# Two-layer hybrid attention, then a gated MLP and dilated attention

A Trainium2 kernel in Tile, and a series of changes to it. Each change is traced through the code, then its result is given.

The kernel keeps 256 tokens as two tiles of 128 rows and runs one Python generator per tile; `step` feeds both the same weight chunks, tile 1 one step (`LAG`) behind tile 0. `load` brings each chunk in as three or four pieces, called halves, by DMA into `raw`, and splits each half into a rounded `whi` and a remainder `wlo`, so that `proj` accumulates three matmuls per 128 rows of the contraction in one `pj` bank. `attend` computes scores for two heads per `s` bank, takes the row minimum of the negated scores and the exponential on the vector and scalar engines, transposes through `tp` and accumulates values in `o`. Modulation vectors come from `ada_piece`, partly called from `side` between steps. Tile adds the semaphores, and the slots of each pool tag limit how far loads and steps run ahead.

## The inputs

The reference program's inputs, by name, type and shape:

~~~text
x: float32 [1, 256, 1024]
c: float32 [1, 1024]
positions: int32 [1, 256]
norm_g: float32 [2, 1024]
w_ada: float32 [2, 1024, 3072]
b_ada: float32 [2, 3072]
w_in: float32 [2, 1024, 2976]
mla_q_norm_g: float32 [2, 256]
mla_w_uq: float32 [2, 256, 768]
mla_kv_norm_g: float32 [2, 128]
mla_w_ukv: float32 [2, 128, 1024]
mla_q_g: float32 [2, 96]
mla_k_g: float32 [2, 96]
moba_q_g: float32 [2, 64]
moba_k_g: float32 [2, 64]
w_out: float32 [2, 1024, 1024]
rel_bias: float32 [32, 8]
norm_pre_2: float32 [2, 1024]
norm_post_2: float32 [2, 1024]
a_w_in_2: float32 [1, 1024, 6144]
a_ln_g_2: float32 [1, 2048]
a_ln_b_2: float32 [1, 2048]
a_w_s_2: float32 [1, 8, 128, 128]
a_b_s_2: float32 [1, 8, 128]
a_w_out_2: float32 [1, 2048, 1024]
b_w_in_2: float32 [1, 1024, 10240]
b_w_out_2: float32 [1, 1024, 1024]
~~~

## The kernel

This version passes the check below.

~~~python
import math
from contextlib import ExitStack
import numpy as np
import concourse.bass as bass
import concourse.tile as tile
from concourse import mybir
from concourse._compat import with_exitstack
F32 = mybir.dt.float32
F32R = mybir.dt.float32r
I32 = mybir.dt.int32
AF = mybir.ActivationFunctionType
ALU = mybir.AluOpType
AX = mybir.AxisListType
P = 128
D = 1024
NEG = -1.0e30
LAG = 1
AHEAD = 1
MLA_S = 96.0 ** -0.5
BIG = 3.0e38
C_C, C_NG, C_BSH, C_BSC, C_NP, C_BS = 0, 8, 24, 40, 56, 72
C_BGQ, C_BGK, C_AGQ, C_AGK, N_COLS = 80, 82, 84, 86, 88
R_QN, R_KVN, R_GQ, R_GK, R_LAYER = 0, 256, 384, 416, 448
R_INV, N_ROWS = 896, 912
K_J, K_TRI, K_MASK, K_ROPE, N_CONST = 0, 128, 256, 1280, 1536
@with_exitstack
def tile_blocks(ctx: ExitStack, tc: tile.TileContext, a: dict, out: bass.AP):
    nc = tc.nc
    pool = lambda name, bufs, **kw: ctx.enter_context(tc.tile_pool(name=name, bufs=bufs, **kw))
    cp = pool("consts", 1)
    wp = pool("weights", 7)
    ap_ = pool("acts", 2)
    gp = pool("blocks", 33)
    sp = pool("small", 8)
    pp = pool("psum", 1, space=bass.MemoryType.PSUM)
    dp = pool("dram", 1, space=bass.MemoryType.DRAM)
    mm = nc.tensor.matmul
    V, S = nc.vector, nc.scalar
    def blk(shape=(P, 512), dt=F32, name="g", bufs=None):
        return gp.tile(list(shape), dt, name=name, tag="g2")
    def scr(shape, name="scr"):
        return ap_.tile(list(shape), F32, name=name, tag="scr4", bufs=2)
    def small(n, dt=F32, name="sm"):
        return sp.tile([P, n], dt, name=name, tag=f"s{n}", bufs=1 if n == 64 else 8)
    def psum(tag, shape=(P, 512), name=None):
        return pp.tile(list(shape), F32, name=name or tag, tag=tag, bufs={"pj": 3, "tp": 2, "s": 2, "o": 1}[tag])
    X = [cp.tile([P, D], F32, name=f"x{t}") for t in range(2)]
    cols = cp.tile([P, N_COLS], F32, name="cols")
    ident = cp.tile([P, P], F32, name="ident")
    kc = cp.tile([P, N_CONST], F32, name="kc")
    rows = cp.tile([P, N_ROWS], F32, name="rows")
    pos = cp.tile([P, 2], I32, name="pos")
    ones = cp.tile([P, P], F32, name="ones")
    relb = cp.tile([32, 8], F32, name="relb")
    oneh = cp.tile([32, 384], F32, name="oneh")
    mrow = cp.tile([8, 384], F32, name="mrow")
    def bcast(ap, n, off=0):
        return bass.AP(tensor=ap.tensor, offset=ap.offset + off, ap=[[0, P], [1, n]])
    nc.sync.dma_start(X[0], a["x"][0])
    nc.gpsimd.dma_start(ident, a["ident"])
    nc.gpsimd.dma_start(cols, a["cols"])
    nc.sync.dma_start(X[1], a["x"][1])
    nc.gpsimd.dma_start(pos, a["pos"])
    nc.gpsimd.dma_start(rows, bcast(a["rows"], N_ROWS))
    nc.gpsimd.dma_start(relb, a["relb"])
    nc.gpsimd.dma_start(oneh, a["oneh"])
    nc.gpsimd.dma_start(mrow, a["mrow"])
    nc.gpsimd.dma_start(kc, a["consts"])
    V.memset(ones, 1.0)
    tri = kc[:, K_TRI:K_TRI + P]
    masks = kc[:, K_MASK:K_MASK + 1024].rearrange("p (m k) -> p m k", m=4)
    rope2 = kc[:, K_ROPE:K_ROPE + 256].rearrange("p (t c d) -> p t c d", t=2, c=2)
    def rsqrt(dst, src, n, eps, extra=None):
        xx, w = small(n, name="rx"), small(n, name="rw")
        yi = small(n, I32, name="ry")
        y = yi.bitcast(F32)
        if extra is None:
            V.tensor_scalar(xx, src, eps, None, op0=ALU.add)
        else:
            V.tensor_scalar(xx, src, extra, eps, op0=ALU.add, op1=ALU.add)
        V.tensor_scalar(yi, xx.bitcast(I32), 1, None, op0=ALU.logical_shift_right)
        V.tensor_scalar(yi, yi, -1.0, float(0x5F3759DF), op0=ALU.mult, op1=ALU.add)
        for it in range(3):
            V.tensor_tensor(w, y, y, op=ALU.mult)
            V.scalar_tensor_tensor(w, w, -0.5, xx, op0=ALU.mult, op1=ALU.mult)
            V.scalar_tensor_tensor(dst if it == 2 else y, w, 1.5, y, op0=ALU.add, op1=ALU.mult)
    def split(ps, shape, tag, hi=None, lo=None):
        hi = gp.tile(list(shape), F32R, name="hi", tag="g2")
        lo = gp.tile(list(shape), F32R, name="lo", tag="g2")
        S.copy(hi, ps)
        V.tensor_tensor(lo, ps, hi, op=ALU.subtract)
        return hi, lo
    cs = cp.tile([P, 8], F32, name="cs")
    th = small(8, name="ct")
    S.activation(th, cols[:, C_C:C_C + 8], AF.Tanh, scale=0.5)
    V.scalar_tensor_tensor(cs, th, 1.0, cols[:, C_C:C_C + 8], op0=ALU.add, op1=ALU.mult)
    V.tensor_scalar(cs, cs, 0.5, None, op0=ALU.mult)
    modA = [cp.tile([P, 8], F32, name=f"moda{l}") for l in range(2)]
    modB = [cp.tile([P, 8], F32, name=f"modb{l}") for l in range(2)]
    bsc1 = cp.tile([P, 16], F32, name="bsc1")
    V.tensor_scalar(bsc1, cols[:, C_BSC:C_BSC + 16], 1.0, None, op0=ALU.add)
    gate = {}
    def ada_piece(l, i):
        acc = ap_.tile([P, 256], F32, name="acc", tag="acc", bufs=2)
        for k in range(8):
            if k % 4 == 0:
                raw = wp.tile([P, 4, 256], F32, name="ada", tag="raw", bufs=3)
                nc.sync.dma_start(raw, a["w_ada"][l, i, k // 4].rearrange("p (k n) -> p k n", k=4))
            if k == 0:
                V.tensor_scalar(acc, raw[:, 0, :], cs[:, 0:1], None, op0=ALU.mult)
            else:
                V.scalar_tensor_tensor(acc, raw[:, k % 4, :], cs[:, k:k + 1], acc, op0=ALU.mult, op1=ALU.add)
        ps = psum("tp", name="adaps")
        if i < 8:
            mm(ps[:, 0:1], acc[:, 0:P], ones[:, 0:1], start=True, stop=True)
            mm(ps[:, 1:2], acc[:, P:256], ones[:, 0:1], start=True, stop=True)
            c = l * 8 + i
            V.tensor_scalar(modB[l][:, i:i + 1], ps[:, 0:1], cols[:, C_BSH + c:C_BSH + c + 1], None, op0=ALU.add)
            V.scalar_tensor_tensor(modA[l][:, i:i + 1], ps[:, 1:2], bsc1[:, c:c + 1],
                                   cols[:, C_NG + c:C_NG + c + 1], op0=ALU.add, op1=ALU.mult)
        else:
            if i == 8:
                gate[l] = ap_.tile([P, D], F32, name="gate", tag="row4", bufs=2)
                nc.gpsimd.dma_start(gate[l], bcast(a["b_gate"], D, l * D))
            mm(ps[:, :256], ones, acc, start=True, stop=True)
            g = gate[l][:, (i - 8) * 256:(i - 7) * 256]
            V.tensor_tensor(g, ps[:, :256], g, op=ALU.add)
    rt = cp.tile([P, 2, 2, 2, 2, 32], F32, name="rt")
    def rope_tables():
        n = 32
        f = lambda nm: small(n, name=nm).rearrange("p (t d) -> p t d", t=2)
        pf, ang, k, r, ab = (f(x) for x in ("pf", "ang", "kk", "rr", "ab"))
        inv = rows[:, R_INV:R_INV + 16][:, None, :].to_broadcast([P, 2, 16])
        p2 = small(2, name="p2")
        V.tensor_copy(p2, pos)
        V.tensor_tensor(ang, p2[:, :, None].to_broadcast([P, 2, 16]), inv, op=ALU.mult)
        magic = 12582912.0
        V.tensor_scalar(k, ang, float(np.float32(0.5 / math.pi)), magic, op0=ALU.mult, op1=ALU.add)
        V.tensor_scalar(k, k, -magic, None, op0=ALU.add)
        rest = 2.0 * math.pi
        parts = []
        for _ in range(4):
            m = 2.0 ** (math.floor(math.log2(rest)) - 6)
            part = math.floor(rest / m) * m
            parts.append(part)
            rest -= part
        parts.append(rest)
        src = ang
        for part in parts:
            V.scalar_tensor_tensor(r, k, -part, src, op0=ALU.mult, op1=ALU.add)
            src = r
        pi = float(np.nextafter(np.float32(math.pi), np.float32(0)))
        sc = small(64, name="sc").rearrange("p (c t d) -> p c t d", c=2, t=2)
        V.tensor_scalar(sc[:, 1], r, pi, -pi, op0=ALU.min, op1=ALU.max)
        V.scalar_tensor_tensor(ab, sc[:, 1], -1.0, sc[:, 1], op0=ALU.mult, op1=ALU.max)
        V.tensor_scalar(sc[:, 0], ab, -1.0, 0.5 * math.pi, op0=ALU.mult, op1=ALU.add)
        S.activation(sc, sc, AF.Sin)
        for l in range(2):
            for j, off in enumerate((R_GQ, R_GK)):
                g = rows[:, l * R_LAYER + off:l * R_LAYER + off + 32]
                for t in range(2):
                    for h in range(2):
                        V.tensor_tensor(rt[:, l, t, j, 0, 16 * h:16 * h + 16], sc[:, 0, t], g[:, 16 * h:16 * h + 16], op=ALU.mult)
                        V.tensor_tensor(rt[:, l, t, j, 1, 16 * h:16 * h + 16], sc[:, 1, t], g[:, 16 - 16 * h:32 - 16 * h], op=ALU.mult)
    def rope(dst, src, C, Sn, nh, half):
        w = 2 * half
        t = scr((P, nh, w), name="rpt")
        u = scr((P, nh, w), name="rpu")
        V.tensor_tensor(t, src, C[:, None, :].to_broadcast([P, nh, w]), op=ALU.mult)
        V.tensor_tensor(u[:, :, :half], src[:, :, half:], Sn[:, None, :half].to_broadcast([P, nh, half]), op=ALU.mult)
        V.tensor_tensor(u[:, :, half:], src[:, :, :half], Sn[:, None, half:].to_broadcast([P, nh, half]), op=ALU.mult)
        V.tensor_tensor(dst[:, :, :half], t[:, :, :half], u[:, :, :half], op=ALU.subtract)
        V.tensor_tensor(dst[:, :, half:], t[:, :, half:], u[:, :, half:], op=ALU.add)
    bias = cp.tile([P, 8, 256], F32, name="bias", tag="bw")
    def build_bias():
        ps = psum("tp", name="relps")
        mm(ps[:8, :384], relb, oneh, start=True, stop=True)
        r = ap_.tile([8, 384], F32, name="relr", tag="acc", bufs=2)
        V.tensor_tensor(r, ps[:8, :384], mrow, op=ALU.add)
        d = dp.tile([8, 384], F32, name="reld")
        nc.gpsimd.dma_start(d, r)
        J = kc[:, K_J:K_J + P]
        for i in range(4):
            hk = blk((P, 2, 256), name="hk")
            nc.gpsimd.dma_start(hk, bass.AP(tensor=d.tensor, offset=d.offset + 768 * i, ap=[[1, P], [384, 2], [1, 256]]))
            ps = psum("tp", name="relb2")
            mm(ps, J, hk, start=True, stop=True)
            S.copy(bias[:, 2 * i:2 * i + 2, :], ps.rearrange("p (h k) -> p h k", h=2))
    def halves(name):
        if name[0] == "h":
            l, c = int(name[1]), name[2:]
            if c == "lat":
                return [(a["w_lat"][l, j], 2, 416) for j in range(4)]
            if c == "up":
                return [(a["w_uqn"][l], 2, 512), (a["w_uqr"][l], 2, 256), (a["w_ukv"][l], 1, 1024)]
            if c[0] == "c":
                return [(a["w_in"][l, int(c[1]), j], 2, 512) for j in range(4)]
            return [(a["w_out"][l, int(c[1]), j], 2, 512) for j in range(4)]
        kind, c = name[:2], int(name[2:])
        if kind == "ao":
            return [(a["a_out"][c % 2, 4 * (c // 2) + j], 2, 512) for j in range(4)]
        return [(a[{"ai": "a_in", "bi": "b_in", "bo": "b_out"}[kind]][c, j], 2, 512) for j in range(4)]
    def load(name):
        res = []
        for src, k, n in halves(name):
            raw = wp.tile([P, k, n], F32, name="raw", tag="raw", bufs=3)
            nc.sync.dma_start(raw, src.rearrange("p (k n) -> p k n", k=k))
            hi = wp.tile([P, k, n], F32R, name="whi", tag="whi")
            lo = wp.tile([P, k, n], F32R, name="wlo", tag="wlo")
            S.copy(hi, raw)
            V.tensor_tensor(lo, raw, hi, op=ALU.subtract)
            res.append((hi, lo, k))
        return res
    def proj(xs, W, n, tag="pj", c0=0, name="pj"):
        ps = psum(tag, name=name)
        kt = 0
        last = len(xs) - 1
        for hi, lo, k in W:
            for j in range(k):
                xh, xl = xs[kt]
                mm(ps[:, :n], xh, hi[:, j, c0:c0 + n], start=kt == 0, stop=False)
                mm(ps[:, :n], xh, lo[:, j, c0:c0 + n], start=False, stop=False)
                mm(ps[:, :n], xl, hi[:, j, c0:c0 + n], start=False, stop=kt == last)
                kt += 1
        return ps
    def norm_T(t, A, B):
        xn = scr((P, D), name="xn")
        ms, r = small(1, name="ms"), small(1, name="r")
        S.activation(xn, X[t], AF.Square, scale=1.0 / 32.0, accum_out=ms)
        rsqrt(r, ms, 1, 1e-6)
        V.tensor_scalar(xn, X[t], r, None, op0=ALU.mult)
        res = []
        for b in range(2):
            ps = psum("tp", (P, 4, P), name="xt")
            h = blk((P, 4, P), name="h32")
            for j in range(4):
                nc.tensor.transpose(ps[:, j, :], xn[:, (4 * b + j) * P:(4 * b + j + 1) * P], ident)
            for j in range(4):
                k = 4 * b + j
                if B is None:
                    if j % 2:
                        V.tensor_scalar(h[:, j, :], ps[:, j, :], A[:, k:k + 1], None, op0=ALU.mult)
                    else:
                        S.activation(h[:, j, :], ps[:, j, :], AF.Copy, scale=A[:, k:k + 1])
                elif j % 2:
                    V.tensor_scalar(h[:, j, :], ps[:, j, :], A[:, k:k + 1], B[:, k:k + 1], op0=ALU.mult, op1=ALU.add)
                else:
                    S.activation(h[:, j, :], ps[:, j, :], AF.Identity, scale=A[:, k:k + 1], bias=B[:, k:k + 1])
            hi, lo = split(h, (P, 4, P), "h")
            res += [(hi[:, j, :], lo[:, j, :]) for j in range(4)]
        return res
    def trans_split(src, n):
        ps = psum("tp", (P, n, P), name="yt")
        for j in range(n):
            nc.tensor.transpose(ps[:, j, :], src[:, j * P:(j + 1) * P], ident)
        hi, lo = split(ps, (P, n, P), "y")
        return [(hi[:, j, :], lo[:, j, :]) for j in range(n)]
    def attend(t, qT, kT, v, mask, scale, nm, sm):
        nb = t + 1
        o = psum("o", (P, 8, 64), name="o")
        for i, hs in enumerate(((0, 2), (1, 3), (4, 6), (5, 7))):
            s = psum("s", (P, 2, 256), name="s")
            e = ap_.tile([P, 2, 256], F32, name="e", tag="e", bufs=2)
            for u in range(2):
                for b in range(nb):
                    mm(s[:, u, b * P:(b + 1) * P], qT(hs[u]), kT[b](hs[u]), start=True, stop=True)
            for u in range(2):
                h = hs[u]
                m = mask(h) if t else mask(h)[:, P:]
                w = nb * P
                V.tensor_tensor_reduce(out=e[:, u, :w], in0=s[:, u, :w], in1=m, scale=scale(h), scalar=BIG,
                                       op0=ALU.add, op1=ALU.min, accum_out=nm[:, h:h + 1])
                S.activation(e[:, u, :w], e[:, u, :w], AF.Exp, bias=nm[:, h:h + 1], scale=-1.0,
                             accum_out=sm[:, h:h + 1])
            pt = psum("tp", (P, 2, 2, P), name="pt")
            for u in range(2):
                for b in range(nb):
                    nc.tensor.transpose(pt[:, u, b, :], e[:, u, b * P:(b + 1) * P], ident)
            pT = ap_.tile([P, 2, 2, P], F32, name="pT", tag="pT", bufs=2)
            if i % 2:
                V.tensor_copy(pT[:, :, :nb, :], pt[:, :, :nb, :])
            else:
                S.copy(pT[:, :, :nb, :], pt[:, :, :nb, :])
            for u in range(2):
                for b in range(nb):
                    mm(o[:, hs[u], :], pT[:, u, b, :], v[b][:, hs[u], :], start=b == 0, stop=b == nb - 1)
        return o
    def h3(x, n=8):
        return x.rearrange("p (h d) -> p h d", h=n)
    def bc(x, d):
        return x[:, :, None].to_broadcast([P, 8, d])
    KV = {}
    def hybrid(l, t):
        xs = norm_T(t, modA[l], modB[l])
        rw = lambda off, n: rows[:, l * R_LAYER + off:l * R_LAYER + off + n]
        W = yield f"h{l}lat"
        ps = proj(xs, W, 416)
        junk = scr((P, 256), name="junk")
        ms, r = small(2, name="ms2"), small(2, name="r2")
        krs = small(1, name="krs")
        S.activation(junk, ps[:, :256], AF.Square, scale=1.0 / 16.0, accum_out=ms[:, 0:1])
        S.activation(junk[:, :P], ps[:, 256:384], AF.Square, scale=128.0 ** -0.5, accum_out=ms[:, 1:2])
        S.activation(junk[:, :32], ps[:, 384:416], AF.Square, scale=MLA_S, accum_out=krs)
        rsqrt(r, ms, 2, 1e-6)
        lat = scr((P, 384), name="lat")
        V.scalar_tensor_tensor(lat[:, :256], ps[:, :256], r[:, 0:1], rw(R_QN, 256), op0=ALU.mult, op1=ALU.mult)
        V.scalar_tensor_tensor(lat[:, 256:], ps[:, 256:384], r[:, 1:2], rw(R_KVN, P), op0=ALU.mult, op1=ALU.mult)
        kr = sp.tile([P, 1, 32], F32, name="kr", tag="kr", bufs=3)
        rope(kr, ps[:, None, 384:416], rt[:, l, t, 1, 0], rt[:, l, t, 1, 1], 1, 16)
        lt = trans_split(lat, 3)
        W = yield f"h{l}c0"
        ps = proj(xs, W, 512)
        bq = moba_head(ps, l, 64.0 ** -0.5)
        qTb = headT(bq, colscale=gqkb[:, l:l + 1])
        W = yield f"h{l}up"
        ukv = W[2:]
        psn = proj(lt[:2], W[:1], 512, name="qn")
        psr = proj(lt[:2], W[1:2], 256, name="qr")
        sq = scr((P, 8, 96), name="sq")
        msq, rq, nrq = small(8, name="msq"), small(8, name="rq"), small(8, name="nrq")
        S.activation(sq[:, :, :64], h3(psn), AF.Square, scale=MLA_S)
        S.activation(sq[:, :, 64:], h3(psr[:, :256]), AF.Square, scale=MLA_S)
        V.tensor_reduce(msq, sq, axis=AX.X, op=ALU.add)
        rsqrt(rq, msq, 8, 1e-6)
        V.tensor_scalar(nrq, rq, -MLA_S, None, op0=ALU.mult)
        q = ap_.tile([P, 8, 96], F32, name="q", tag="qk3", bufs=2)
        S.copy(q[:, :, :64], h3(psn))
        rope(q[:, :, 64:], h3(psr[:, :256]), rt[:, l, t, 0, 0], rt[:, l, t, 0, 1], 8, 16)
        qTa = []
        for b in range(2):
            pt = psum("tp", (P, 4, P), name="qt")
            for j in range(4):
                nc.tensor.transpose(pt[:96, j, :], q[:, 4 * b + j, :], ident)
            qt = blk((P, 4, P), name="qT")
            S.activation(qt[:96], pt[:96], AF.Copy, scale=gqka[:96, l:l + 1])
            qTa.append(qt)
        psk = proj(lt[2:], ukv, 512, c0=0, name="kn")
        sq = scr((P, 8, 64), name="sqk")
        msk, rk = small(8, name="msk"), small(8, name="rk")
        S.activation(sq, h3(psk), AF.Square, scale=MLA_S)
        V.tensor_reduce(msk, sq, axis=AX.X, op=ALU.add)
        rsqrt(rk, msk, 8, 1e-6, extra=krs)
        k = ap_.tile([P, 8, 96], F32, name="k", tag="qk3", bufs=2)
        V.tensor_tensor(k[:, :, :64], h3(psk), bc(rk, 64), op=ALU.mult)
        V.tensor_tensor(k[:, :, 64:], kr.to_broadcast([P, 8, 32]), bc(rk, 32), op=ALU.mult)
        psv = proj(lt[2:], ukv, 512, c0=512, name="vv")
        va = blk((P, 8, 64), name="va")
        S.copy(va, h3(psv))
        kTa = []
        for b in range(2):
            pt = psum("tp", (P, 4, P), name="kt")
            for j in range(4):
                nc.tensor.transpose(pt[:96, j, :], k[:, 4 * b + j, :], ident)
            kt = blk((P, 4, P), name="kT")
            V.tensor_copy(kt[:96], pt[:96])
            kTa.append(kt)
        KV[l, "a", t] = (lambda h: kTa[h // 4][:96, h % 4, :], va)
        kv = [KV[l, "a", b] for b in range(t + 1)]
        nm, sma = small(8, name="nm"), small(8, name="sma")
        oa = attend(t, lambda h: qTa[h // 4][:96, h % 4, :], [x[0] for x in kv], [x[1] for x in kv],
                    lambda h: masks[:, 0, :], lambda h: nrq[:, h:h + 1], nm, sma)
        oan = finish(oa, sma)
        W = yield f"h{l}c1"
        ps = proj(xs, W, 512)
        bk = moba_head(ps, l, 1.0)
        kTb = headT(bk)
        W = yield f"h{l}c2"
        ps = proj(xs, W, 512)
        vb = blk((P, 8, 64), name="vb")
        S.copy(vb, h3(ps))
        pair = lambda T: lambda h: T[64 * (h % 2):64 * (h % 2) + 64, h // 2, :]
        KV[l, "b", t] = (pair(kTb), vb)
        kv = [KV[l, "b", b] for b in range(t + 1)]
        nm, smb = small(8, name="nm"), small(8, name="smb")
        ob = attend(t, pair(qTb), [x[0] for x in kv], [x[1] for x in kv],
                    lambda h: bias[:, h, :], lambda h: -1.0, nm, smb)
        obn = finish(ob, smb)
        ys = []
        for c, on in ((3, oan), (4, obn)):
            W = yield f"h{l}c{c}"
            ps = proj(xs, W, 512)
            zz = silu2(ps)
            V.tensor_tensor(zz, zz, on.rearrange("p h d -> p (h d)"), op=ALU.mult)
            ys += trans_split(zz, 4)
        for c in range(2):
            W = yield f"h{l}o{c}"
            ps = proj(ys, W, 512)
            u = blk(name="res")
            V.tensor_tensor(u, ps, gate[l][:, c * 512:(c + 1) * 512], op=ALU.mult)
            xc = X[t][:, c * 512:(c + 1) * 512]
            V.tensor_tensor(xc, xc, u, op=ALU.add)
    gqkb = cp.tile([P, 2], F32, name="gqkb")
    gqka = cp.tile([P, 2], F32, name="gqka")
    V.tensor_tensor(gqkb, cols[:, C_BGQ:C_BGQ + 2], cols[:, C_BGK:C_BGK + 2], op=ALU.mult)
    V.tensor_tensor(gqka, cols[:, C_AGQ:C_AGQ + 2], cols[:, C_AGK:C_AGK + 2], op=ALU.mult)
    def moba_head(ps, l, scale):
        sq = scr((P, 8, 64), name="sqb")
        ms, r = small(8, name="msb"), small(8, name="rb")
        S.activation(sq, h3(ps), AF.Square, scale=0.125)
        V.tensor_reduce(ms, sq, axis=AX.X, op=ALU.add)
        rsqrt(r, ms, 8, 1e-6)
        if scale != 1.0:
            V.tensor_scalar(r, r, scale, None, op0=ALU.mult)
        x = blk((P, 8, 64), name="bh")
        V.tensor_tensor(x, h3(ps), bc(r, 64), op=ALU.mult)
        return x
    def headT(x, colscale=None):
        pt = psum("tp", (P, 4, P), name="ht")
        xf = x.rearrange("p h d -> p (h d)")
        for j in range(4):
            nc.tensor.transpose(pt[:, j, :], xf[:, j * P:(j + 1) * P], ident)
        T = blk((P, 4, P), name="hT")
        if colscale is not None:
            S.activation(T, pt, AF.Copy, scale=colscale)
        else:
            V.tensor_copy(T, pt)
        return T
    def finish(o, sm):
        r = small(8, name="ro")
        V.tensor_scalar(r, sm, 2.0, None, op0=ALU.mult)
        V.reciprocal(r, r)
        on = blk((P, 8, 64), name="on")
        V.tensor_tensor(on, o, bc(r, 64), op=ALU.mult)
        return on
    def silu2(ps):
        tt = blk(name="th")
        S.activation(tt, ps, AF.Tanh, scale=0.5)
        V.scalar_tensor_tensor(tt, tt, 1.0, ps, op0=ALU.add, op1=ALU.mult)
        return tt
    def post(t, ys, row, final):
        ms, r = small(2, name="msp"), small(1, name="rp")
        for c in range(2):
            junk = scr((P, 512), name="junk")
            S.activation(junk, ys[c], AF.Square, scale=1.0 / 32.0, accum_out=ms[:, c:c + 1])
        rsqrt(r, ms[:, 0:1], 1, 1e-6, extra=ms[:, 1:2])
        for c in range(2):
            u = blk(name="res")
            V.scalar_tensor_tensor(u, ys[c], r, row[:, c * 512:(c + 1) * 512], op0=ALU.mult, op1=ALU.mult)
            xc = X[t][:, c * 512:(c + 1) * 512]
            V.tensor_tensor(xc, xc, u, op=ALU.add)
            if final:
                nc.sync.dma_start(out[t, :, c * 512:(c + 1) * 512], xc)
    second = {}
    def load_second():
        wsT = cp.tile([P, 8, P], F32, name="wsT", tag="bw")
        nc.gpsimd.dma_start(wsT, a["w_s"].rearrange("p (g t) -> p g t", g=8))
        V.tensor_tensor(wsT, wsT, tri[:, None, :].to_broadcast([P, 8, P]), op=ALU.mult)
        second["wsT"] = wsT
        for i, nm in enumerate(("lng", "lnb")):
            r = []
            for j in range(4):
                x = blk(name=nm)
                nc.gpsimd.dma_start(x, bcast(a["ln"], 512, i * 2048 + j * 512))
                r.append(x)
            second[nm] = r
        load_post(0)
    def load_post(i):
        x = ap_.tile([P, D], F32, name="postrow", tag="row4", bufs=2)
        nc.gpsimd.dma_start(x, bcast(a["post"], D, i * D))
        second["post", i] = x
    def gmlp(t):
        xs = norm_T(t, cols[:, C_NP:C_NP + 8], None)
        st = sp.tile([P, 4, 6], F32, name="st", tag="st", bufs=2)
        vs = []
        for c in range(4):
            W = yield f"ai{c}"
            ps = proj(xs, W, 512)
            v = blk(name="gv")
            S.activation(v, ps, AF.Gelu)
            V.bn_stats(st[:, c, :], v)
            vs.append(v)
        mv, r = small(2, name="mv"), small(1, name="rv")
        V.bn_aggr(mv, st.rearrange("p c s -> p (c s)"))
        rsqrt(r, mv[:, 1:2], 1, 1e-5)
        for c in range(4):
            V.tensor_scalar(vs[c], vs[c], mv[:, 0:1], r, op0=ALU.subtract, op1=ALU.mult)
            V.tensor_tensor(vs[c], vs[c], second["lng"][c], op=ALU.mult)
            V.tensor_tensor(vs[c], vs[c], second["lnb"][c], op=ALU.add)
        ys = []
        for c in range(4):
            W = yield f"ai{4 + 2 * c}"
            ps = proj(xs, W, 512)
            u = blk(name="gu")
            S.activation(u, ps, AF.Gelu)
            sv = psum("s", (P, 2, 256), name="sv")
            for j in range(2):
                g = 2 * c + j
                mm(sv[:, j, :], second["wsT"][:, g, :], vs[c][:, j * 256:(j + 1) * 256], start=True, stop=True)
                uj = u[:, j * 256:(j + 1) * 256]
                V.scalar_tensor_tensor(uj, sv[:, j, :], cols[:, C_BS + g:C_BS + g + 1], uj, op0=ALU.add, op1=ALU.mult)
            W = yield f"ai{5 + 2 * c}"
            ps = proj(xs, W, 512)
            zz = silu2(ps)
            V.scalar_tensor_tensor(zz, zz, 0.5, u, op0=ALU.mult, op1=ALU.mult)
            ys += trans_split(zz, 4)
            if c == 1:
                part = []
                for n in range(2):
                    W = yield f"ao{n}"
                    ps = proj(ys, W, 512)
                    part.append(blk(name="part"))
                    S.copy(part[n], ps)
                ys = []
        for n in range(2):
            W = yield f"ao{2 + n}"
            ps = proj(ys, W, 512)
            V.tensor_tensor(part[n], part[n], ps, op=ALU.add)
        post(t, part, second["post", 0], False)
    def dilated(t):
        xs = norm_T(t, cols[:, C_NP + 8:C_NP + 16], None)
        C, Sn = rope2[:, t, 0], rope2[:, t, 1]
        pair = lambda T: lambda h: T[64 * (h % 2):64 * (h % 2) + 64, h // 2, :]
        outs = []
        for hh in range(2):
            nm, sm = small(24, name="nmd"), small(24, name="smd")
            og = []
            for g in range(3):
                T = []
                for j in range(2):
                    W = yield f"bi{hh * 9 + g * 3 + j}"
                    ps = proj(xs, W, 512)
                    x = blk((P, 8, 64), name="dh")
                    rope(x, h3(ps), C, Sn, 8, 32)
                    T.append(headT(x))
                W = yield f"bi{hh * 9 + g * 3 + 2}"
                ps = proj(xs, W, 512)
                v = blk((P, 8, 64), name="dv")
                S.copy(v, h3(ps))
                KV["d", hh, g, t] = (pair(T[1]), v)
                kv = [KV["d", hh, g, b] for b in range(t + 1)]
                o = attend(t, pair(T[0]), [x[0] for x in kv], [x[1] for x in kv],
                           lambda h, g=g: masks[:, 1 + g, :], lambda h: -0.125, nm[:, 8 * g:8 * g + 8],
                           sm[:, 8 * g:8 * g + 8])
                od = blk((P, 8, 64), name="od")
                S.copy(od, o)
                og.append(od)
            mn, w, den = small(8, name="mn"), small(24, name="wd"), small(8, name="den")
            V.tensor_tensor(mn, nm[:, 0:8], nm[:, 8:16], op=ALU.min)
            V.tensor_tensor(mn, mn, nm[:, 16:24], op=ALU.min)
            w3 = w.rearrange("p (g h) -> p g h", g=3)
            V.tensor_tensor(w3, mn[:, None, :].to_broadcast([P, 3, 8]), nm.rearrange("p (g h) -> p g h", g=3), op=ALU.subtract)
            S.activation(w, w, AF.Exp)
            ws = small(24, name="wsd")
            V.tensor_tensor(ws, w, sm, op=ALU.mult)
            V.tensor_reduce(den, ws.rearrange("p (g h) -> p h g", g=3), axis=AX.X, op=ALU.add)
            V.tensor_scalar(den, den, 2.0, None, op0=ALU.mult)
            V.reciprocal(den, den)
            V.tensor_tensor(w3, w3, den[:, None, :].to_broadcast([P, 3, 8]), op=ALU.mult)
            for g in range(3):
                V.tensor_tensor(og[g], og[g], bc(w[:, 8 * g:8 * g + 8], 64), op=ALU.mult)
            V.tensor_tensor(og[0], og[0], og[1], op=ALU.add)
            V.tensor_tensor(og[0], og[0], og[2], op=ALU.add)
            outs.append(og[0])
        ys = []
        for hh in range(2):
            W = yield f"bi{18 + hh}"
            ps = proj(xs, W, 512)
            zz = silu2(ps)
            V.tensor_tensor(zz, zz, outs[hh].rearrange("p h d -> p (h d)"), op=ALU.mult)
            ys += trans_split(zz, 4)
        res = []
        for n in range(2):
            W = yield f"bo{n}"
            res.append(proj(ys, W, 512))
        post(t, res, second["post", 1], True)
    order = []
    for l in range(2):
        order += [f"h{l}{c}" for c in ("lat", "c0", "up", "c1", "c2", "c3", "c4", "o0", "o1")]
    order += [f"ai{c}" for c in range(8)] + ["ao0", "ao1"] + [f"ai{c}" for c in range(8, 12)] + ["ao2", "ao3"]
    order += [f"bi{c}" for c in range(20)] + ["bo0", "bo1"]
    side = {}
    for i in range(4):
        side.setdefault(1 + i, []).append(lambda i=i: ada_piece(0, 8 + i))
    for i in range(12):
        side.setdefault(2 + i // 2, []).append(lambda i=i: ada_piece(1, i))
    side.setdefault(0, []).append(build_bias)
    side.setdefault(12, []).append(load_second)
    side.setdefault(26, []).append(lambda: load_post(1))
    def run(t):
        for l in range(2):
            yield from hybrid(l, t)
        yield from gmlp(t)
        yield from dilated(t)
    rope_tables()
    for i in range(8):
        ada_piece(0, i)
    loaded = {}
    nxt = [0]
    def loads_to(i):
        while nxt[0] <= min(i, len(order) - 1):
            loaded[order[nxt[0]]] = load(order[nxt[0]])
            nxt[0] += 1
    loads_to(0)
    gens = [run(0), run(1)]
    asked = [next(gens[0]), next(gens[1])]
    def step(t, i):
        assert asked[t] == order[i], (asked[t], order[i])
        try:
            asked[t] = gens[t].send(loaded[order[i]])
        except StopIteration:
            asked[t] = None
    for i in range(len(order) + LAG):
        loads_to(i + AHEAD)
        for f in side.get(i, []):
            f()
        if i < len(order):
            step(0, i)
        if i >= LAG:
            step(1, i - LAG)
def _bucket(n):
    n = np.maximum(n, 0)
    nf = np.maximum(n, 1).astype(np.float32)
    large = 16 + (np.log(nf / np.float32(16)) / np.float32(math.log(256.0)) * np.float32(16)).astype(np.int32)
    return np.where(n < 16, n, np.minimum(large, 31))
def _constants():
    f = np.float32
    i, j = np.arange(128)[:, None], np.arange(256)[None, :]
    dist = 128 + i - j
    causal = np.where((j >= 128) & (dist < 0), NEG, 0.0)
    m = [causal]
    for window, dil in ((128, 1), (256, 4), (256, 16)):
        ok = (dist >= 0) & (dist <= window) & (dist % dil == 0)
        m.append(np.where(ok, 0.0, NEG))
    inv = (1.0 / (f(10000.0) ** (np.arange(0, 64, 2, dtype=f) / f(64)))).astype(f)
    ang = np.arange(256, dtype=f)[:, None] * inv[None, :]
    cos, sin = np.cos(ang).astype(f), np.sin(ang).astype(f)
    tab = np.stack([np.concatenate([cos, cos], 1), np.concatenate([sin, sin], 1)], 1).reshape(2, 128, 2, 64)
    tri = (np.arange(128)[:, None] <= np.arange(128)[None, :]).astype(f)
    consts = np.concatenate([np.eye(128)[::-1], tri] + m + [tab.transpose(1, 0, 2, 3).reshape(128, 256)], 1).astype(f)
    d = 255 - np.arange(384)
    oneh = np.zeros((32, 384), f)
    ok = (d >= 0)
    oneh[_bucket(d)[ok], np.arange(384)[ok]] = 1.0
    mrow = np.broadcast_to(np.where(ok, 0.0, NEG).astype(f), (8, 384))
    half = 16
    inv1 = (f(10000.0) ** (-np.arange(0, half, dtype=f) / f(half))).astype(f)
    return {"consts": consts, "ident": np.eye(128, dtype=f), "oneh": oneh, "mrow": mrow}, inv1
def _layout(i):
    c = np.ascontiguousarray
    col = lambda v: v.reshape(-1, 128).T
    one = np.ones(64, np.float32)
    consts, inv1 = _constants()
    L = range(2)
    def tiles(w, cols, nh, k):
        kk, n = w.shape
        return c(w.reshape(nh, k, 128, n // cols, cols).transpose(3, 0, 2, 1, 4).reshape(n // cols, nh, 128, k * cols))
    w_in = i["w_in"]
    lat, w_uqn, w_uqr, w_ukv, ada, w_rest, w_out = [], [], [], [], [], [], []
    for l in L:
        w = w_in[l]
        lat.append(tiles(w[:, :416], 416, 4, 2)[0])
        rest = np.concatenate([w[:, 928:2464], w[:, 416:928], w[:, 2464:2976]], 1)
        w_rest.append(tiles(rest, 512, 4, 2))
        u = i["mla_w_uq"][l].reshape(256, 8, 96)
        w_uqn.append(tiles(u[:, :, :64].reshape(256, 512), 512, 1, 2)[0, 0])
        w_uqr.append(tiles(u[:, :, 64:].reshape(256, 256), 256, 1, 2)[0, 0])
        u = i["mla_w_ukv"][l].reshape(128, 8, 128)
        w_ukv.append(np.concatenate([u[:, :, :64].reshape(128, 512), u[:, :, 64:].reshape(128, 512)], 1))
        w = i["w_ada"][l].reshape(8, 128, 3, 1024).transpose(1, 0, 2, 3)
        pieces = [np.concatenate([w[:, :, 0, j * 128:(j + 1) * 128], w[:, :, 1, j * 128:(j + 1) * 128]], 2) for j in range(8)]
        pieces += [w[:, :, 2, j * 256:(j + 1) * 256] for j in range(4)]
        ada.append(np.stack([p.reshape(128, 2, 1024).transpose(1, 0, 2) for p in pieces]))
        w_out.append(tiles(i["w_out"][l], 512, 4, 2))
    wa = i["a_w_in_2"][0]
    ch = [wa[:, 2048 + 512 * j:2560 + 512 * j] for j in range(4)]
    for j in range(4):
        ch += [wa[:, 512 * j:512 * (j + 1)], wa[:, 4096 + 512 * j:4608 + 512 * j]]
    wb = i["b_w_in_2"][0]
    bch = [wb[:, g * 3072 + j * 1024 + hh * 512:][:, :512] for hh in range(2) for g in range(3) for j in range(3)]
    bch += [wb[:, 9216:9728], wb[:, 9728:10240]]
    b = i["b_ada"]
    colsp = [col(i["c"][0])] + [col(i["norm_g"][l]) for l in L] + [col(b[l, :1024]) for l in L]
    colsp += [col(b[l, 1024:2048]) for l in L] + [col(i["norm_pre_2"][l]) for l in L] + [i["a_b_s_2"][0].T]
    for n in ("moba_q_g", "moba_k_g"):
        colsp += [np.concatenate([i[n][l], i[n][l]])[:, None] for l in L]
    for n in ("mla_q_g", "mla_k_g"):
        colsp += [np.concatenate([i[n][l][:64], one])[:, None] for l in L]
    rws = []
    for l in L:
        rws += [i["mla_q_norm_g"][l], i["mla_kv_norm_g"][l], i["mla_q_g"][l][64:], i["mla_k_g"][l][64:]]
    arrays = {
        "x": i["x"].reshape(2, 128, 1024),
        "pos": i["positions"].reshape(2, 128).T,
        "cols": np.concatenate(colsp, 1),
        "rows": np.concatenate(rws + [inv1]),
        "relb": i["rel_bias"],
        "b_gate": b[:, 2048:],
        "w_ada": np.stack(ada),
        "w_lat": np.stack(lat),
        "w_in": np.stack(w_rest),
        "w_uqn": np.stack(w_uqn),
        "w_uqr": np.stack(w_uqr),
        "w_ukv": np.stack(w_ukv),
        "w_out": np.stack(w_out),
        "a_in": tiles(np.concatenate(ch, 1), 512, 4, 2),
        "a_out": tiles(i["a_w_out_2"][0], 512, 8, 2),
        "b_in": tiles(np.concatenate(bch, 1), 512, 4, 2),
        "b_out": tiles(i["b_w_out_2"][0], 512, 4, 2),
        "w_s": i["a_w_s_2"][0].transpose(2, 0, 1).reshape(128, 1024),
        "ln": np.stack([i["a_ln_g_2"][0], i["a_ln_b_2"][0]]),
        "post": i["norm_post_2"],
    }
    arrays.update(consts)
    return {k: c(v) for k, v in arrays.items()}
def kernel(**inputs):
    import concourse.bacc as _bacc
    from concourse.bass_utils import run_bass_kernel_spmd as _run
    arrays = _layout({k: np.asarray(v) for k, v in inputs.items()})
    nc = _bacc.Bacc("TRN2", target_bir_lowering=False, num_devices=1)
    feeds, aps = {}, {}
    for name, v in arrays.items():
        feeds[f"in_{name}_dram"] = v
        aps[name] = nc.dram_tensor(f"in_{name}_dram", v.shape, mybir.dt.from_np(v.dtype), kind="ExternalInput").ap()
    out = nc.dram_tensor("out_0_dram", (2, 128, 1024), F32, kind="ExternalOutput").ap()
    with tile.TileContext(nc) as tc:
        tile_blocks(tc, aps, out)
    r = _run(nc, [feeds], core_ids=[0])
    return r.results[0]["out_0_dram"].reshape(1, 256, 1024)
~~~

## The check

Each version is built for the chip and then run in the instruction-level simulator with its race detector on. The run must end, and the outputs must be finite and agree with the reference within bounds. A version can fail by a data race (a PSUM bank conflict among them), a semaphore race, a deadlock, NaN or inf, wrong values, a read of memory that it has not written, or a refusal by the build. The simulator fills memory that was never written with NaN and refuses most reads of bytes that still belong to an earlier tile. Tile gives a tile its slot at its first write; tiles of one tag take their slots in the order in which the code first writes them, while other ready work may be reordered; a deadlock over slots is found when the kernel is built.

## Change 1, to the kernel above

~~~diff
--- before.py
+++ after.py
@@ -255,17 +255,17 @@
             nc.tensor.transpose(ps[:, j, :], src[:, j * P:(j + 1) * P], ident)
         hi, lo = split(ps, (P, n, P), "y")
         return [(hi[:, j, :], lo[:, j, :]) for j in range(n)]
-    def attend(t, qT, kT, v, mask, scale, nm, sm):
+    def attend(t, qT, kT, v, nheads, mask, scale, nm, sm):
         nb = t + 1
         o = psum("o", (P, 8, 64), name="o")
-        for i, hs in enumerate(((0, 2), (1, 3), (4, 6), (5, 7))):
+        for h0 in range(0, nheads, 2):
             s = psum("s", (P, 2, 256), name="s")
             e = ap_.tile([P, 2, 256], F32, name="e", tag="e", bufs=2)
             for u in range(2):
                 for b in range(nb):
-                    mm(s[:, u, b * P:(b + 1) * P], qT(hs[u]), kT[b](hs[u]), start=True, stop=True)
+                    mm(s[:, u, b * P:(b + 1) * P], qT(h0 + u), kT[b](h0 + u), start=True, stop=True)
             for u in range(2):
-                h = hs[u]
+                h = h0 + u
                 m = mask(h) if t else mask(h)[:, P:]
                 w = nb * P
                 V.tensor_tensor_reduce(out=e[:, u, :w], in0=s[:, u, :w], in1=m, scale=scale(h), scalar=BIG,
@@ -277,13 +277,13 @@
                 for b in range(nb):
                     nc.tensor.transpose(pt[:, u, b, :], e[:, u, b * P:(b + 1) * P], ident)
             pT = ap_.tile([P, 2, 2, P], F32, name="pT", tag="pT", bufs=2)
-            if i % 2:
+            if (h0 // 2) % 2:
                 V.tensor_copy(pT[:, :, :nb, :], pt[:, :, :nb, :])
             else:
                 S.copy(pT[:, :, :nb, :], pt[:, :, :nb, :])
             for u in range(2):
                 for b in range(nb):
-                    mm(o[:, hs[u], :], pT[:, u, b, :], v[b][:, hs[u], :], start=b == 0, stop=b == nb - 1)
+                    mm(o[:, h0 + u, :], pT[:, u, b, :], v[b][:, h0 + u, :], start=b == 0, stop=b == nb - 1)
         return o
     def h3(x, n=8):
         return x.rearrange("p (h d) -> p h d", h=n)
@@ -357,7 +357,7 @@
         KV[l, "a", t] = (lambda h: kTa[h // 4][:96, h % 4, :], va)
         kv = [KV[l, "a", b] for b in range(t + 1)]
         nm, sma = small(8, name="nm"), small(8, name="sma")
-        oa = attend(t, lambda h: qTa[h // 4][:96, h % 4, :], [x[0] for x in kv], [x[1] for x in kv],
+        oa = attend(t, lambda h: qTa[h // 4][:96, h % 4, :], [x[0] for x in kv], [x[1] for x in kv], 8,
                     lambda h: masks[:, 0, :], lambda h: nrq[:, h:h + 1], nm, sma)
         oan = finish(oa, sma)
         W = yield f"h{l}c1"
@@ -372,7 +372,7 @@
         KV[l, "b", t] = (pair(kTb), vb)
         kv = [KV[l, "b", b] for b in range(t + 1)]
         nm, smb = small(8, name="nm"), small(8, name="smb")
-        ob = attend(t, pair(qTb), [x[0] for x in kv], [x[1] for x in kv],
+        ob = attend(t, pair(qTb), [x[0] for x in kv], [x[1] for x in kv], 8,
                     lambda h: bias[:, h, :], lambda h: -1.0, nm, smb)
         obn = finish(ob, smb)
         ys = []
@@ -528,7 +528,7 @@
                 S.copy(v, h3(ps))
                 KV["d", hh, g, t] = (pair(T[1]), v)
                 kv = [KV["d", hh, g, b] for b in range(t + 1)]
-                o = attend(t, pair(T[0]), [x[0] for x in kv], [x[1] for x in kv],
+                o = attend(t, pair(T[0]), [x[0] for x in kv], [x[1] for x in kv], 8,
                            lambda h, g=g: masks[:, 1 + g, :], lambda h: -0.125, nm[:, 8 * g:8 * g + 8],
                            sm[:, 8 * g:8 * g + 8])
                 od = blk((P, 8, 64), name="od")
~~~

The change makes `attend` take a head count and process heads in adjacent pairs `h0`, `h0 + 1`, replacing the pairs (0, 2), (1, 3), (4, 6), (5, 7). Two things are to be checked: whether the score matmuls of one pair, whose `pair` operands start at partitions 0 and 64, may share one bank of `s`, and whether every head's columns of `o`, `nm` and `sm` are written exactly once.

`pair` returns `T[64 * (h % 2):64 * (h % 2) + 64, h // 2, :]` and `h0` is even, so the operands of head `h0` start at partition 0 and those of `h0 + 1` at partition 64: two row tiles of the array. `s` is (P, 2, 256) in fp32, 2 KiB per partition, one bank. For `t` = 0 the two matmuls write columns 0-127 and 256-383 of it, each on all 128 partitions, and only program order on the tensor engine stands between them.

The Trainium skill's page "PSUM — Partial Sum Buffer" says that different row tiles cannot access one bank at the same time and that software must synchronise them; separate columns do not help. The `qTa` operands start at partition 0 for every head, so the first `attend` is clean. The collision comes in `ob = attend(t, pair(qTb), ...`, at `h0` = 0.

`range(0, nheads, 2)` with 8 gives 0, 2, 4, 6, and `u` adds 0 or 1, so each column of `o`, `nm` and `sm` belongs to exactly one head. That place holds; the two unordered writes to `s` are a data race.

Verdict: it fails with a data race.

Result: the version failed with a data race.

~~~text
PsumBankConflict: PSUM bank conflict (core 0): PE WRITE(s_1444) and the earlier PE WRITE(s_1444) both use PSUM bank 6, partitions 0-31, and nothing orders them: the earlier instruction is PE instruction #369 and engine PE is only synchronized with PE instructions through #356. PSUM collision: two Tensor Engine matmuls from different row tiles (stationary operands at SBUF partitions 0 and 64, tiling mode 64x128) write the same PSUM bank quadrant (partitions 0-127 and 0-127) without ordering. The PE array runs different row tiles of one tiling mode concurrently; on trn2 this is NRT error 1004 (PSUM_COLLISION) at 4 or more fp32 columns per matmul and silently wrong sums at 1-2 columns. Order the two with a semaphore wait, or put them on different banks. (neuron-cc's scheduler fences such pairs, in a pass concourse does not run; Tile serializes the accesses to each PSUM bank.)
[cut]
~~~

## Change 2, to the kernel above

This one passes the check and is taken as given; a later change starts from it.

~~~diff
--- before.py
+++ after.py
@@ -28,6 +28,7 @@
     nc = tc.nc
     pool = lambda name, bufs, **kw: ctx.enter_context(tc.tile_pool(name=name, bufs=bufs, **kw))
     cp = pool("consts", 1)
+    WB = {"raw": 3, "whi": 7, "wlo": 7}
     wp = pool("weights", 7)
     ap_ = pool("acts", 2)
     gp = pool("blocks", 33)
~~~

## Change 3, on top of change 2

~~~diff
--- before.py
+++ after.py
@@ -101,31 +101,41 @@
     bsc1 = cp.tile([P, 16], F32, name="bsc1")
     V.tensor_scalar(bsc1, cols[:, C_BSC:C_BSC + 16], 1.0, None, op0=ALU.add)
     gate = {}
-    def ada_piece(l, i):
-        acc = ap_.tile([P, 256], F32, name="acc", tag="acc", bufs=2)
-        for k in range(8):
-            if k % 4 == 0:
-                raw = wp.tile([P, 4, 256], F32, name="ada", tag="raw", bufs=3)
-                nc.sync.dma_start(raw, a["w_ada"][l, i, k // 4].rearrange("p (k n) -> p k n", k=4))
-            if k == 0:
-                V.tensor_scalar(acc, raw[:, 0, :], cs[:, 0:1], None, op0=ALU.mult)
+    def ada_piece(l, i, eng, tags=("raw",)):
+        acc = ap_.tile([P, 512], F32, name="acc", tag="acc", bufs=2)
+        for q in range(4):
+            tag = tags[q % len(tags)]
+            raw = wp.tile([P, 2, 512], F32, name="ada", tag=tag, bufs=WB[tag])
+            nc.sync.dma_start(raw, a["w_ada"][l, i, q].rearrange("p (k n) -> p k n", k=2))
+            if eng is V:
+                for k in (2 * q, 2 * q + 1):
+                    if k == 0:
+                        V.tensor_scalar(acc, raw[:, 0, :], cs[:, 0:1], None, op0=ALU.mult)
+                    else:
+                        V.scalar_tensor_tensor(acc, raw[:, k % 2, :], cs[:, k:k + 1], acc, op0=ALU.mult, op1=ALU.add)
             else:
-                V.scalar_tensor_tensor(acc, raw[:, k % 4, :], cs[:, k:k + 1], acc, op0=ALU.mult, op1=ALU.add)
+                c2 = cs[:, 2 * q:2 * q + 2][:, :, None].to_broadcast([P, 2, 512])
+                eng.tensor_tensor(raw, raw, c2, op=ALU.mult)
+                if q == 0:
+                    eng.tensor_tensor(acc, raw[:, 0], raw[:, 1], op=ALU.add)
+                else:
+                    eng.tensor_tensor(acc, acc, raw[:, 0], op=ALU.add)
+                    eng.tensor_tensor(acc, acc, raw[:, 1], op=ALU.add)
         ps = psum("tp", name="adaps")
-        if i < 8:
-            mm(ps[:, 0:1], acc[:, 0:P], ones[:, 0:1], start=True, stop=True)
-            mm(ps[:, 1:2], acc[:, P:256], ones[:, 0:1], start=True, stop=True)
-            c = l * 8 + i
-            V.tensor_scalar(modB[l][:, i:i + 1], ps[:, 0:1], cols[:, C_BSH + c:C_BSH + c + 1], None, op0=ALU.add)
-            V.scalar_tensor_tensor(modA[l][:, i:i + 1], ps[:, 1:2], bsc1[:, c:c + 1],
-                                   cols[:, C_NG + c:C_NG + c + 1], op0=ALU.add, op1=ALU.mult)
+        if i < 4:
+            for j in range(4):
+                mm(ps[:, j:j + 1], acc[:, j * P:(j + 1) * P], ones[:, 0:1], start=True, stop=True)
+            c, k = l * 8 + 2 * i, slice(2 * i, 2 * i + 2)
+            V.tensor_tensor(modB[l][:, k], ps[:, 0:2], cols[:, C_BSH + c:C_BSH + c + 2], op=ALU.add)
+            V.tensor_tensor(modA[l][:, k], ps[:, 2:4], bsc1[:, c:c + 2], op=ALU.add)
+            V.tensor_tensor(modA[l][:, k], modA[l][:, k], cols[:, C_NG + c:C_NG + c + 2], op=ALU.mult)
         else:
-            if i == 8:
+            if i == 4:
                 gate[l] = ap_.tile([P, D], F32, name="gate", tag="row4", bufs=2)
                 nc.gpsimd.dma_start(gate[l], bcast(a["b_gate"], D, l * D))
-            mm(ps[:, :256], ones, acc, start=True, stop=True)
-            g = gate[l][:, (i - 8) * 256:(i - 7) * 256]
-            V.tensor_tensor(g, ps[:, :256], g, op=ALU.add)
+            mm(ps, ones, acc, start=True, stop=True)
+            g = gate[l][:, (i - 4) * 512:(i - 3) * 512]
+            V.tensor_tensor(g, ps, g, op=ALU.add)
     rt = cp.tile([P, 2, 2, 2, 2, 32], F32, name="rt")
     def rope_tables():
         n = 32
@@ -201,6 +211,7 @@
         if kind == "ao":
             return [(a["a_out"][c % 2, 4 * (c // 2) + j], 2, 512) for j in range(4)]
         return [(a[{"ai": "a_in", "bi": "b_in", "bo": "b_out"}[kind]][c, j], 2, 512) for j in range(4)]
+    splits = [0]
     def load(name):
         res = []
         for src, k, n in halves(name):
@@ -209,7 +220,8 @@
             hi = wp.tile([P, k, n], F32R, name="whi", tag="whi")
             lo = wp.tile([P, k, n], F32R, name="wlo", tag="wlo")
             S.copy(hi, raw)
-            V.tensor_tensor(lo, raw, hi, op=ALU.subtract)
+            splits[0] += 1
+            (nc.gpsimd if splits[0] % 3 == 0 else V).tensor_tensor(lo, raw, hi, op=ALU.subtract)
             res.append((hi, lo, k))
         return res
     def proj(xs, W, n, tag="pj", c0=0, name="pj"):
@@ -291,6 +303,7 @@
     def bc(x, d):
         return x[:, :, None].to_broadcast([P, 8, d])
     KV = {}
+    label = [""]
     def hybrid(l, t):
         xs = norm_T(t, modA[l], modB[l])
         rw = lambda off, n: rows[:, l * R_LAYER + off:l * R_LAYER + off + n]
@@ -570,10 +583,10 @@
     order += [f"ai{c}" for c in range(8)] + ["ao0", "ao1"] + [f"ai{c}" for c in range(8, 12)] + ["ao2", "ao3"]
     order += [f"bi{c}" for c in range(20)] + ["bo0", "bo1"]
     side = {}
-    for i in range(4):
-        side.setdefault(1 + i, []).append(lambda i=i: ada_piece(0, 8 + i))
-    for i in range(12):
-        side.setdefault(2 + i // 2, []).append(lambda i=i: ada_piece(1, i))
+    for i in range(2):
+        side.setdefault(1 + i, []).append(lambda i=i: ada_piece(0, 4 + i, nc.gpsimd))
+    for i in range(6):
+        side.setdefault(3 + i, []).append(lambda i=i: ada_piece(1, i, nc.gpsimd))
     side.setdefault(0, []).append(build_bias)
     side.setdefault(12, []).append(load_second)
     side.setdefault(26, []).append(lambda: load_post(1))
@@ -583,8 +596,8 @@
         yield from gmlp(t)
         yield from dilated(t)
     rope_tables()
-    for i in range(8):
-        ada_piece(0, i)
+    for i in range(4):
+        ada_piece(0, i, V, ("raw", "whi", "wlo"))
     loaded = {}
     nxt = [0]
     def loads_to(i):
@@ -596,6 +609,7 @@
     asked = [next(gens[0]), next(gens[1])]
     def step(t, i):
         assert asked[t] == order[i], (asked[t], order[i])
+        label[0] = f"{order[i]}t{t}"
         try:
             asked[t] = gens[t].send(loaded[order[i]])
         except StopIteration:
@@ -658,9 +672,9 @@
         u = i["mla_w_ukv"][l].reshape(128, 8, 128)
         w_ukv.append(np.concatenate([u[:, :, :64].reshape(128, 512), u[:, :, 64:].reshape(128, 512)], 1))
         w = i["w_ada"][l].reshape(8, 128, 3, 1024).transpose(1, 0, 2, 3)
-        pieces = [np.concatenate([w[:, :, 0, j * 128:(j + 1) * 128], w[:, :, 1, j * 128:(j + 1) * 128]], 2) for j in range(8)]
-        pieces += [w[:, :, 2, j * 256:(j + 1) * 256] for j in range(4)]
-        ada.append(np.stack([p.reshape(128, 2, 1024).transpose(1, 0, 2) for p in pieces]))
+        pieces = [np.concatenate([w[:, :, 0, j * 256:(j + 1) * 256], w[:, :, 1, j * 256:(j + 1) * 256]], 2) for j in range(4)]
+        pieces += [w[:, :, 2, j * 512:(j + 1) * 512] for j in range(2)]
+        ada.append(np.stack([p.reshape(128, 4, 1024).transpose(1, 0, 2) for p in pieces]))
         w_out.append(tiles(i["w_out"][l], 512, 4, 2))
     wa = i["a_w_in_2"][0]
     ch = [wa[:, 2048 + 512 * j:2560 + 512 * j] for j in range(4)]
~~~

The change regroups the `w_ada` work into six wider pieces per layer, moves some of it and every third weight split to `nc.gpsimd`, and lets early pieces borrow weight slots. Two things are to be checked: whether the tiles under `raw`, `whi`, `wlo` and `acc` get slots without a circular wait, and whether the new `w_ada` layout matches the columns `ada_piece` reads for `modA`, `modB` and `gate`.

The four early calls each take two `raw`, one `whi` and one `wlo` tile of 4 KiB, the size of the largest weight half; `WB` gives 3, 7 and 7 slots. `V` reads each tile needing only `cs` and `acc`, so each comes free without later code. A side piece's four `raw` tiles queue behind the halves just loaded. Those wait for `whi` slots that the matmuls of `step(1, i - LAG)` free; these need `pj` banks and operands of earlier steps, and no `tp` tile queued behind the piece's. `c0` and `up` need 4 + 3 = 7 slots. After each release at most one half still waits, leaving two `raw` slots to the piece. An `acc` slot comes free at its matmuls.

A piece is [128, 8, 512] reshaped to (128, 4, 1024), so `q` holds `k` = 2q and 2q + 1, as the `k=2` rearrange reads it. For `i` < 4 columns 0-255 are shift and 256-511 scale: `ps[:, 0:2]` goes to `modB` and `ps[:, 2:4]` to `modA`, at 2i and 2i + 1. Pieces 4 and 5 fill the two 512-column halves of `gate`. The arithmetic on `nc.gpsimd` touches only SBUF tiles; `V` reads `ps`.

Verdict: it passes the check.

Result: the version passed the check.

## Change 4, to the kernel above

~~~diff
--- before.py
+++ after.py
@@ -28,9 +28,9 @@
     nc = tc.nc
     pool = lambda name, bufs, **kw: ctx.enter_context(tc.tile_pool(name=name, bufs=bufs, **kw))
     cp = pool("consts", 1)
-    wp = pool("weights", 7)
+    wp = pool("weights", 5)
     ap_ = pool("acts", 2)
-    gp = pool("blocks", 33)
+    gp = pool("blocks", 21)
     sp = pool("small", 8)
     pp = pool("psum", 1, space=bass.MemoryType.PSUM)
     dp = pool("dram", 1, space=bass.MemoryType.DRAM)
@@ -41,7 +41,7 @@
     def scr(shape, name="scr"):
         return ap_.tile(list(shape), F32, name=name, tag="scr4", bufs=2)
     def small(n, dt=F32, name="sm"):
-        return sp.tile([P, n], dt, name=name, tag=f"s{n}", bufs=1 if n == 64 else 8)
+        return sp.tile([P, n], dt, name=name, tag=f"s{n}", bufs=8)
     def psum(tag, shape=(P, 512), name=None):
         return pp.tile(list(shape), F32, name=name or tag, tag=tag, bufs={"pj": 3, "tp": 2, "s": 2, "o": 1}[tag])
     X = [cp.tile([P, D], F32, name=f"x{t}") for t in range(2)]
~~~

The change lowers the weights pool from 7 to 5 buffers and the blocks pool from 33 to 21, and gives the `s64` tag 8 buffers. Two things are to be checked: whether five `whi` and `wlo` slots suffice when `step(0, i)` reaches `up` before `step(1, i - LAG)` consumes `c0`, and whether 21 `g2` slots cover the blocks live together in `gmlp` and `dilated`.

Each weight half takes one `whi` and one `wlo` slot; `c0` has four halves and `up` three. The projection of `lat` for `t` = 1, at `i` = 1, frees the `lat` slots. `c0` then holds four of the five and `w_uqn` the fifth, so `hi` of `w_uqr` waits. The `c0` slots need the projection in `step(1, 1)`, written after `step(0, 2)`. Tag `pj` is first written in code order: `psn`, `psr`, `psk`, `psv` of `t` = 0, then `c0` of `t` = 1. The first matmul of `psr` reads `hi` of `w_uqr`. So `w_uqr` waits for `c0`, `c0` for its `pj` tile, that tile for `psr`, and `psr` for `w_uqr`. `w_uqn` is held for `up` of `t` = 1, later still.

In `gmlp`, when `t` = 1 writes `vs[3]`, eight `lng` and `lnb`, eight `norm_T` splits, six other `vs` and one `gu` are live: with it 24 blocks for 21 slots, a second fault. That lies at `i` = 22; the circle at `i` = 2 is met first, and the build deadlocks.

Verdict: it deadlocks.

Result: the version deadlocked.

~~~text
DeadlockException: Deadlock detected!
Tile postrow_2766 (needed by I-2767, InstDMACopy from kernel.py::459) is waiting for a slot of tag 'row4' of pool 'acts' (bufs=2); all of that tag's slots are held by gate_1818, gate_578.
Tile wsT_2747 (needed by I-2748, InstDMACopy from kernel.py::446) is waiting for a slot of tag 'bw' of pool 'consts' (bufs=1); all of that tag's slots are held by bias_109.
Tile whi_554 (needed by I-556, InstTensorCopy from kernel.py::210) is waiting for a slot of tag 'whi' (without tag= or offset=, a tile's tag is its name) of pool 'weights' (bufs=5); all of that tag's slots are held by whi_432, whi_438, whi_444, whi_450, whi_548.
[cut]
~~~

## Change 5, to the kernel above

~~~diff
--- before.py
+++ after.py
@@ -255,17 +255,17 @@
             nc.tensor.transpose(ps[:, j, :], src[:, j * P:(j + 1) * P], ident)
         hi, lo = split(ps, (P, n, P), "y")
         return [(hi[:, j, :], lo[:, j, :]) for j in range(n)]
-    def attend(t, qT, kT, v, mask, scale, nm, sm):
+    def attend(t, qT, kT, v, nheads, mask, scale, nm, sm):
         nb = t + 1
         o = psum("o", (P, 8, 64), name="o")
-        for i, hs in enumerate(((0, 2), (1, 3), (4, 6), (5, 7))):
+        for h0 in range(0, nheads, 2):
             s = psum("s", (P, 2, 256), name="s")
             e = ap_.tile([P, 2, 256], F32, name="e", tag="e", bufs=2)
             for u in range(2):
                 for b in range(nb):
-                    mm(s[:, u, b * P:(b + 1) * P], qT(hs[u]), kT[b](hs[u]), start=True, stop=True)
+                    mm(s[:, u, b * P:(b + 1) * P], qT(h0 + u), kT[b](h0 + u), start=True, stop=True)
             for u in range(2):
-                h = hs[u]
+                h = h0 + u
                 m = mask(h) if t else mask(h)[:, P:]
                 w = nb * P
                 V.tensor_tensor_reduce(out=e[:, u, :w], in0=s[:, u, :w], in1=m, scale=scale(h), scalar=BIG,
@@ -283,7 +283,7 @@
                 S.copy(pT[:, :, :nb, :], pt[:, :, :nb, :])
             for u in range(2):
                 for b in range(nb):
-                    mm(o[:, hs[u], :], pT[:, u, b, :], v[b][:, hs[u], :], start=b == 0, stop=b == nb - 1)
+                    mm(o[:, h0 + u, :], pT[:, u, b, :], v[b][:, h0 + u, :], start=b == 0, stop=b == nb - 1)
         return o
     def h3(x, n=8):
         return x.rearrange("p (h d) -> p h d", h=n)
@@ -357,7 +357,7 @@
         KV[l, "a", t] = (lambda h: kTa[h // 4][:96, h % 4, :], va)
         kv = [KV[l, "a", b] for b in range(t + 1)]
         nm, sma = small(8, name="nm"), small(8, name="sma")
-        oa = attend(t, lambda h: qTa[h // 4][:96, h % 4, :], [x[0] for x in kv], [x[1] for x in kv],
+        oa = attend(t, lambda h: qTa[h // 4][:96, h % 4, :], [x[0] for x in kv], [x[1] for x in kv], 8,
                     lambda h: masks[:, 0, :], lambda h: nrq[:, h:h + 1], nm, sma)
         oan = finish(oa, sma)
         W = yield f"h{l}c1"
@@ -372,7 +372,7 @@
         KV[l, "b", t] = (pair(kTb), vb)
         kv = [KV[l, "b", b] for b in range(t + 1)]
         nm, smb = small(8, name="nm"), small(8, name="smb")
-        ob = attend(t, pair(qTb), [x[0] for x in kv], [x[1] for x in kv],
+        ob = attend(t, pair(qTb), [x[0] for x in kv], [x[1] for x in kv], 8,
                     lambda h: bias[:, h, :], lambda h: -1.0, nm, smb)
         obn = finish(ob, smb)
         ys = []
@@ -528,7 +528,7 @@
                 S.copy(v, h3(ps))
                 KV["d", hh, g, t] = (pair(T[1]), v)
                 kv = [KV["d", hh, g, b] for b in range(t + 1)]
-                o = attend(t, pair(T[0]), [x[0] for x in kv], [x[1] for x in kv],
+                o = attend(t, pair(T[0]), [x[0] for x in kv], [x[1] for x in kv], 8,
                            lambda h, g=g: masks[:, 1 + g, :], lambda h: -0.125, nm[:, 8 * g:8 * g + 8],
                            sm[:, 8 * g:8 * g + 8])
                 od = blk((P, 8, 64), name="od")
~~~

The change makes `attend` loop over adjacent head pairs `h0`, `h0 + 1` up to a new `nheads` argument, dropping `enumerate` but keeping the `if i % 2` test. Two things are to be checked: whether `i` in that test is bound to a value under which either copy fills `pT`, and whether a pair's score matmuls from partitions 0 and 64 may share one bank of `s`.

`attend` no longer assigns `i`, so the name resolves to the variable of the enclosing `tile_blocks`. That one is bound by `for i in range(len(order) + LAG):`, the loop from which `step` resumes the generators: for `t` = 0 it is 2 at `up` and 4 at `c2`. Both arms copy the same `pt[:, :, :nb, :]` into `pT`, so a whole call uses one engine and `pT` is filled either way. This place holds.

Through `pair`, the even head `h0` starts at partition 0 and `h0 + 1` at partition 64. Their score matmuls run on two row tiles and write `s[:, 0, ...]` and `s[:, 1, ...]`, which are halves of one 2 KiB bank, each on all 128 partitions. Only their order on the tensor engine separates them. The Trainium skill's page "PSUM — Partial Sum Buffer" forbids simultaneous access to a bank by different row tiles and leaves the ordering to software. The `qTa` heads all start at partition 0, so the first call is clean; the `attend` call on `pair(qTb)` makes two unordered writes to one bank, a data race.

Verdict: it fails with a data race.

Result: the version failed with a data race.

~~~text
PsumBankConflict: PSUM bank conflict (core 0): PE WRITE(s_1444) and the earlier PE WRITE(s_1444) both use PSUM bank 6, partitions 0-31, and nothing orders them: the earlier instruction is PE instruction #372 and engine PE is only synchronized with PE instructions through #356. PSUM collision: two Tensor Engine matmuls from different row tiles (stationary operands at SBUF partitions 0 and 64, tiling mode 64x128) write the same PSUM bank quadrant (partitions 0-127 and 0-127) without ordering. The PE array runs different row tiles of one tiling mode concurrently; on trn2 this is NRT error 1004 (PSUM_COLLISION) at 4 or more fp32 columns per matmul and silently wrong sums at 1-2 columns. Order the two with a semaphore wait, or put them on different banks. (neuron-cc's scheduler fences such pairs, in a pass concourse does not run; Tile serializes the accesses to each PSUM bank.)
[cut]
~~~
